# A change to a kernel

A Trainium2 kernel in Tile for eight cores. Each change is traced through the code before it is run; then its result is given, and at the end why.

## The inputs

From the reference program:

~~~python
D_MODEL = 1024
BATCH = 1
SEQ = 1024
DEPTH = 1
DEC_BATCH = 1
DEC_SEQ = 512
PAST_LEN = 128
N_HEADS_M = 4
DH_M = 256
W_M = N_HEADS_M * DH_M
CHUNK = 64
N_HEADS_A = 16
N_KV_A = 4
GROUP_A = N_HEADS_A // N_KV_A
DH_A = 64
W_A = N_HEADS_A * DH_A
Q_BLOCK = 128
GRID_W = 64
AXIS_DIM = DH_A // 2
ROPE_THETA = 10000.0
EPS = 1e-6
SPLIT_SIZES = (W_M, W_M, W_M, W_M, W_M, 4 * N_HEADS_M,
               W_A, N_KV_A * DH_A, N_KV_A * DH_A, W_A, D_MODEL, D_MODEL)
N_IN_COLS = sum(SPLIT_SIZES)
kernel_name = "hybrid_mlstm_gqa_axial_encoder"
_drawn_inputs = setup_float32
def setup_float32(seed: int = 0) -> dict:
    key = jax.random.key(0)
    ks = jax.random.split(key, 14)
    nrm = jax.random.normal
    x_prompt = nrm(ks[0], (BATCH, SEQ, D_MODEL), jnp.float32)
    x_sample = nrm(ks[1], (DEC_BATCH, DEC_SEQ, D_MODEL), jnp.float32)
    w_in = nrm(ks[2], (DEPTH, D_MODEL, N_IN_COLS), jnp.float32) * D_MODEL ** -0.5
    ib = 0.1 * nrm(ks[3], (DEPTH, 2, 1, N_HEADS_M), jnp.float32)
    fb = jnp.linspace(3.0, 6.0, N_HEADS_M, dtype=jnp.float32) + 0.1 * nrm(ks[4], (DEPTH, 2, 1, N_HEADS_M), jnp.float32)
    b_if = jnp.concatenate([ib, fb], axis=2)
    norm_pre = 1.0 + 0.05 * nrm(ks[5], (DEPTH, D_MODEL), jnp.float32)
    q_gain = 1.0 + 0.05 * nrm(ks[6], (DEPTH, DH_A), jnp.float32)
    k_gain = 1.0 + 0.05 * nrm(ks[7], (DEPTH, DH_A), jnp.float32)
    w_mo = nrm(ks[8], (DEPTH, W_M, D_MODEL), jnp.float32) * W_M ** -0.5
    w_ao = nrm(ks[9], (DEPTH, W_A, D_MODEL), jnp.float32) * W_A ** -0.5
    w_out = nrm(ks[10], (DEPTH, D_MODEL, D_MODEL), jnp.float32) * D_MODEL ** -0.5
    norm_final = 1.0 + 0.05 * nrm(ks[11], (D_MODEL,), jnp.float32)
    return {"x_prompt": x_prompt, "x_sample": x_sample, "w_in": w_in, "b_if": b_if,
            "norm_pre": norm_pre, "q_gain": q_gain, "k_gain": k_gain, "w_mo": w_mo,
            "w_ao": w_ao, "w_out": w_out, "norm_final": norm_final}
def setup_float32(seed=0):
    import zlib
    import numpy as np
    out = dict(_drawn_inputs(seed))
    spreads = {}
    factors = {'q_gain': 8.0, 'k_gain': 8.0, 'w_ao': 2.946}
    for name, (base, spread) in spreads.items():
        noise = np.random.default_rng([zlib.crc32(name.encode()), seed]).standard_normal(out[name].shape)
        drawn = base * np.exp(spread * noise) if base else spread * noise
        out[name] = __import__('jax').numpy.asarray(drawn.astype(out[name].dtype))
    for name, factor in factors.items():
        out[name] = (out[name] * factor).astype(out[name].dtype)
    return out
def setup_inputs():
    return {k: jnp.asarray(v).astype(jnp.bfloat16) for k, v in setup_float32(0).items()}
~~~

## The kernel

This version passes the check below.

~~~python
import functools
import numpy as np
from concourse import mybir, bass
from concourse.libnrt import (
    TRN2_NUM_CORES_PER_NODE as NODE,
    PhysicalAddress,
    get_dma_mask_from_physical,
    logical_to_physical_core_id,
)
from concourse.kernels.custom_comms.operand import DstId, remote_transfer
BF = mybir.dt.bfloat16
F16 = mybir.dt.float16
F32 = mybir.dt.float32
I32 = mybir.dt.int32
A = mybir.ActivationFunctionType
ALU = mybir.AluOpType
AX = mybir.AxisListType
POOL = mybir.EngineType.Pool
EPS = 1e-6
D = 1024
KT = 8
def input_shard_spec():
    head = ("core_b", "hbm")
    return {
        "x_prompt": (None, ("core_a", "core_b", "hbm"), None),
        "x_sample": (None, "core_a", None),
        "b_if": (None, None, None, head),
        "w_mo": (None, None, head),
        "w_ao": (None, None, head),
    }
@functools.cache
def _phys(par):
    return [logical_to_physical_core_id(l, par, trn_type="TRN2") for l in range(NODE)]
def _targets(arm, ranks, per):
    lg = arm.logical
    base = lg - lg % 8
    ph = _phys(arm.node_id_4 & 1)
    avail = {d: get_dma_mask_from_physical(ph[lg], ph[base + d]) for d in ranks}
    taken, out = 0, {}
    for d in sorted(ranks, key=lambda d: avail[d].bit_count()):
        e = [i for i in range(15, -1, -1) if (avail[d] & ~taken) >> i & 1][:per]
        assert len(e) == per
        m = sum(1 << i for i in e)
        taken |= m
        pa = PhysicalAddress.from_phys(ph[base + d])
        out[d] = (d, DstId(rid=pa.rid, pnc=pa.pnc), m)
    return [out[d] for d in ranks]
def _tables():
    pos = np.arange(1024)
    half = 16
    fr = (10000.0 ** (-np.arange(0, 32, 2, dtype=np.float32) / 32)).astype(np.float32)
    ar = (pos // 64).astype(np.float32)[:, None] * fr[None]
    ac = (pos % 64).astype(np.float32)[:, None] * fr[None]
    c = np.concatenate([np.cos(ar), np.cos(ar), np.cos(ac), np.cos(ac)], 1)
    s = np.concatenate([-np.sin(ar), np.sin(ar), -np.sin(ac), np.sin(ac)], 1)
    rope = np.concatenate([c, s], 1).astype(np.float16)
    i = np.arange(128)
    eye = np.eye(128, dtype=np.float32)
    tri_f = (i[:, None] <= i[None]).astype(np.float32)
    tri_b = (i[:, None] >= i[None]).astype(np.float32)
    cst = np.concatenate([eye, tri_f, tri_b, np.ones((128, 128), np.float32)], 1)
    sel = np.zeros((2, 64, 18), np.float32)
    hfv = np.zeros((2, 128, 2), np.float32)
    for hf in range(2):
        hfv[hf, :, 0] = hf
        hfv[hf, :, 1] = 1 - hf
        for d in range(3):
            row0 = (0, 32, 0 if hf else 32)[d]
            for t in range(6):
                g = hf * 4 + t if t < 4 else 8 + hf * 2 + t - 4
                sel[hf, row0 + g, d * 6 + t] = -1.0
    return rope, cst, sel, hfv
PIECES = ((512, 256, 4), (0, 256, 0), (256, 256, 2))
class Kernel:
    def __init__(self, tc, ins, outs):
        self.tc, self.nc, self.ins, self.outs = tc, tc.nc, ins, outs
    def rsqrt16(self, pool, v, n, tag):
        V = self.nc.vector
        y = pool.tile([128, n], F32, name=tag + "_y")
        z = pool.tile([128, n], F32, name=tag + "_z")
        w = pool.tile([128, n], F32, name=tag + "_w")
        t = pool.tile([128, n], F32, name=tag + "_t")
        i = pool.tile([128, n], I32, name=tag + "_i")
        V.tensor_single_scalar(i[:], v.bitcast(I32), 1, op=ALU.arith_shift_right)
        V.tensor_scalar(y[:].bitcast(I32), i[:], -1.0, float(0x5F3759DF), op0=ALU.mult, op1=ALU.add)
        for src, dst, c in ((y, z, 3.0), (z, w, 12.0)):
            if n == 1:
                V.scalar_tensor_tensor(t[:], src[:], src[:], v, op0=ALU.mult, op1=ALU.mult)
            else:
                V.tensor_tensor(t[:], src[:], src[:], op=ALU.mult)
                V.tensor_tensor(t[:], t[:], v, op=ALU.mult)
            V.scalar_tensor_tensor(dst[:], t[:], c, src[:], op0=ALU.subtract, op1=ALU.mult)
        return w
    def rpow(self, pool, ss, tag, n=1):
        G = self.nc.gpsimd
        v = pool.tile([128, n], F32, name=tag + "_v")
        r = pool.tile([128, n], F32, name=tag + "_r")
        G.tensor_scalar(v[:], ss, EPS, None, op0=ALU.add)
        G.tensor_tensor(r[:], v[:], self.mhalf[:, 0:n], op=ALU.pow)
        return r
    def run(self):
        tc, nc, ins, outs = self.tc, self.nc, self.ins, self.outs
        V, S, G, T = nc.vector, nc.scalar, nc.gpsimd, nc.tensor
        rope, cst, sel, hfv = _tables()
        rope_d = nc.inline_tensor(rope, name="rope_tab")
        cst_d = nc.inline_tensor(cst, name="cst_tab")
        id16_d = nc.inline_tensor(np.eye(128, dtype=np.float16), name="id16_tab")
        hot_d = nc.inline_tensor(np.ascontiguousarray(np.broadcast_to(np.tile(np.eye(4, dtype=np.float32), (1, 4))[:, None], (4, 128, 16))), name="hot_tab")
        hfv_d = nc.inline_tensor(hfv, name="hfv_tab")
        with (
            tc.sbuf_pool(name="const", bufs=1) as P,
            tc.sbuf_pool(name="wts", bufs=4) as WT,
            tc.sbuf_pool(name="work", bufs=2) as W,
            tc.psum_pool(name="pst", bufs=2) as PB,
            tc.psum_pool(name="pmm", bufs=2) as PM,
            tc.psum_pool(name="pacc", bufs=1) as PA,
            tc.tile_pool(name="dram", bufs=1, space=bass.MemoryType.DRAM) as DP,
        ):
            def psum(shape, dt=F32):
                return PM.tile(shape, dt, name="mm", tag="mm")
            def pmx():
                return PB.tile([128, 512], F32, name="pmx", tag="pmx")
            def pst():
                return PB.tile([128, 512], F32, name="pst", tag="pst")
            def acc(shape, dt=F32):
                return PA.tile(shape, dt, name="acc", tag="acc")
            def gt(shape, dt=F32):
                return PA.tile(shape, dt, name="gt", tag="gt")
            def pre(i, shape, dt=F32):
                return PB.tile(shape, dt, name="pre", tag=("pst", "pmx")[i % 2])
            ld = nc.sync.dma_start
            self.mhalf = P.tile([128, 2], F32, name="mhalf")
            G.memset(self.mhalf[:], -0.5)
            warm = P.tile([128, 1], F32, name="warm")
            S.activation(warm[:], self.mhalf[:, 0:1], A.Exp)
            x_sb = [W.tile([128, D], BF, name="x_sb", tag="k2", bufs=3) for _ in range(3)]
            ld(out=x_sb[0][:], in_=ins["x_prompt"][0])
            id16 = P.tile([128, 128], F16, name="id16")
            g8 = P.tile([8, 128], BF, name="g8")
            ld(out=id16[:], in_=id16_d[:, :])
            ld(out=x_sb[1][:], in_=ins["x_sample"][0, 0:128, :])
            ld(out=g8[:], in_=ins["norm_pre"][0].rearrange("(k p) -> k p", p=128))
            ld(out=x_sb[2][:], in_=ins["x_sample"][0, 128:256, :])
            pid = nc.sync.partition_id()
            h = nc.sync.snap(pid % 4)
            hf = nc.sync.snap(pid // 4)
            w_in = ins["w_in"][0].rearrange("(kt p) n -> p kt n", p=128)
            def wtile(name):
                return WT.tile([128, KT, 512], BF, name=name, tag="w")
            wA, wV, wkq, wC, wG = (wtile(n) for n in ("wA", "wV", "wkq", "wC", "wG"))
            wk, wq = wkq[:, :, 0:256], wkq[:, :, 256:512]
            ld(out=wA[:, :, 0:256], in_=w_in[:, :, bass.ds(h * 256 + 5136, 256)])
            ld(out=wA[:, :, 256:320], in_=w_in[:, :, bass.ds(h * 64 + 6160, 64)])
            ld(out=wA[:, :, 320:384], in_=w_in[:, :, bass.ds(h * 64 + 6416, 64)])
            ld(out=wA[:, :, 384:400], in_=w_in[:, :, 5120:5136])
            gains = P.tile([128, 2, 64], BF, name="gains")
            ld(out=gains[:, 0], in_=ins["q_gain"][0].partition_broadcast(128))
            ld(out=gains[:, 1], in_=ins["k_gain"][0].partition_broadcast(128))
            rp = W.tile([128, 6, 128], F16, name="rp", tag="pr")
            ld(out=rp[:, 4:6], in_=rope_d[bass.ds(hf * 256, 256), :].rearrange("(t p) d -> p t d", p=128))
            ld(out=rp[:, 0:4], in_=rope_d[bass.ds(hf * 512, 512), :].rearrange("(t p) d -> p t d", p=128))
            hot = P.tile([128, 16], F32, name="hot")
            ld(out=hot[:], in_=hot_d[bass.ds(h, 1)].rearrange("a p d -> p (a d)"))
            hfs = P.tile([128, 2], F32, name="hfs")
            ld(out=hfs[:], in_=hfv_d[bass.ds(hf, 1)].rearrange("a p d -> p (a d)"))
            bif = P.tile([128, 4], BF, name="bif")
            ld(out=bif[:], in_=ins["b_if"][0].rearrange("a b c -> (a b c)").partition_broadcast(128))
            wam = wtile("wam")
            wao, wmo = wam[:, :, 0:256], wam[:, :, 256:512]
            wout = [wtile("wout0"), wtile("wout1")]
            ident = P.tile([128, 4, 128], F32, name="ident")
            idf, trif, trib, onesm = (ident[:, i] for i in range(4))
            def late_loads():
                ld(out=wV[:, :, 0:256], in_=w_in[:, :, bass.ds(h * 256 + 2048, 256)])
                ld(out=wV[:, :, 256:512], in_=w_in[:, :, bass.ds(h * 256 + 6672, 256)])
                ld(out=ident[:], in_=cst_d[:, :].rearrange("p (a b) -> p a b", a=4))
                ld(out=wk, in_=w_in[:, :, bass.ds(h * 256 + 1024, 256)])
                ld(out=wq, in_=w_in[:, :, bass.ds(h * 256, 256)])
                ld(out=wC[:, :, 0:256], in_=w_in[:, :, bass.ds(h * 256 + 3072, 256)])
                ld(out=wC[:, :, 256:512], in_=w_in[:, :, bass.ds(h * 256 + 4096, 256)])
                ld(out=wG[:, :, 0:256], in_=w_in[:, :, bass.ds(h * 256 + 7696, 256)])
                ld(out=wG[:, :, 256:512], in_=w_in[:, :, bass.ds(h * 256 + 8720, 256)])
                ld(out=wao, in_=ins["w_ao"][0].rearrange("(kt p) n -> p kt n", p=128))
                ld(out=wmo, in_=ins["w_mo"][0].rearrange("(kt p) n -> p kt n", p=128))
                for i in range(2):
                    ld(out=wout[i][:], in_=ins["w_out"][0].rearrange("(kt p) n -> p kt n", p=128)[:, :, i * 512:(i + 1) * 512])
            kT_o = P.tile([128, 2, 768], F16, name="kT_o")
            v_o = P.tile([128, 6, 257], F16, name="v_o")
            ka_o = P.tile([65, 768], F16, name="ka_o")
            va_o = P.tile([128, 6, 65], F16, name="va_o")
            xTp = P.tile([128, 4, KT, 128], F16, name="xTp")
            fins = P.tile([128, 4, D], BF, name="fins")
            finp = P.tile([128, 7, D], BF, name="finp")
            gall = P.tile([128, 2, 24], F32, name="gall")
            gaA = [P.tile([128, 4, 2, 256], BF, name="gaA%d" % i) for i in range(3)]
            gaM = [P.tile([128, 4, 2, 256], BF, name="gaM%d" % i) for i in range(3)]
            mgr_s = P.tile([128, 4, 2, 64], BF, name="mgr_s")
            mgr_p = P.tile([128, 4, 2, 128], BF, name="mgr_p")
            G.memset(ka_o[64:65, :], 64.0)
            kT = P.tile([128, 2, 768], F16, name="kT")
            v_w = P.tile([128, 6, 257], F16, name="v_w")
            kaT = P.tile([65, 768], F16, name="kaT")
            va_w = P.tile([128, 6, 65], F16, name="va_w")
            G.memset(v_w[:, :, 256:257], 1.0)
            G.memset(va_w[:, :, 64:65], 2.0)
            G.memset(kaT[64:65, :], 64.0)
            gown = P.tile([128, 24], F32, name="gown")
            with tc.collective(
                replica_groups=[list(range(8))],
                shared_outs=[xTp[:], kT_o[:], v_o[:], ka_o[:], va_o[:], gall[:], mgr_s[:], mgr_p[:], finp[:], fins[:]] + [x[:] for x in gaA + gaM],
                sems=18,
            ) as cc:
                yo_s, yo_p = self.body(locals())
                pid_a = nc.partition_id()
            with tc.If(pid_a == 0):
                ld(out=outs[1][0, 0:64, :], in_=yo_s[0:64])
                ld(out=outs[1][0, 64:128, :], in_=fins[64:128, 0])
                ld(out=outs[1][0, 128:512, :].rearrange("(a p) d -> p a d", p=128), in_=fins[:, 1:4])
                ld(out=outs[0][0, 0:128, :], in_=yo_p[:])
                for r0, r1 in ((1, 3), (4, 5), (3, 4), (5, 6), (6, 8)):
                    ld(out=outs[0][0, r0 * 128:r1 * 128, :].rearrange("(a p) d -> p a d", p=128), in_=finp[:, r0 - 1:r1 - 1])
    def body(self, env):
        import types
        g = types.SimpleNamespace(**{k: v for k, v in env.items() if k != "self"})
        tc, nc = self.tc, self.nc
        V, S, G, T = nc.vector, nc.scalar, nc.gpsimd, nc.tensor
        P, W, cc = g.P, g.W, g.cc
        psum, pst, pmx, acc, gt, pre = g.psum, g.pst, g.pmx, g.acc, g.gt, g.pre
        mm = T.matmul
        def send(slot, src, dst, dsts, per):
            for arm in tc.SwitchCoreId([POOL], n=NODE):
                r = arm.logical % 8
                tg = _targets(arm, dsts(r), per)
                cc.remote_dma_fused([
                    remote_transfer(dst_ids=[d], dma_engine_mask=m, remote_sem=cc.sems[slot].sem, src=src(dr), dst=dst(r))
                    for dr, d, m in tg
                ])
        def got(slot, inc, buf, ns):
            cc.wait_inc(cc.sems[slot], inc, acquire=[buf], expected_ns=ns)
        pg = acc([128, 8])
        mm(pg[:], g.g8[:], g.id16[0:8, 0:8], start=True, stop=True)
        gcol = P.tile([128, 8], F32, name="gcol")
        V.tensor_copy(gcol[:], pg[:])
        def tables(c, sl, first):
            if first:
                G.tensor_scalar(gsc[:, 0, c], g.gains[:, c], 1.0 / 16, None, op0=ALU.mult)
                for f in range(2):
                    G.tensor_copy(gw[:, c, :, f], gv[:, c, :, 1 - f])
            for i in range(2):
                G.tensor_tensor(cosg[:, i, c, sl], g.rp[:, sl, i * 64:(i + 1) * 64], gsc[:, i, c].unsqueeze(1).to_broadcast([128, sl.stop - sl.start, 64]), op=ALU.mult)
        gsc = W.tile([128, 2, 2, 64], F32, name="gsc", tag="h0")
        gv = gsc[:, 0].rearrange("p c (x f d) -> p c x f d", x=2, f=2)
        gw = gsc[:, 1].rearrange("p c (x f d) -> p c x f d", x=2, f=2)
        cosg = W.tile([128, 2, 2, 6, 64], F32, name="cosg", tag="cg", bufs=1)
        group = lambda r: [r // 4 * 4 + i for i in range(4)]
        xTp = g.xTp
        xTs = P.tile([128, KT, 256], F16, name="xTs")
        ssq = W.tile([128, 3], F32, name="ssq")
        junk = W.tile([128, D], BF, name="junk", tag="sq", bufs=1)
        junk2 = W.tile([128, D], BF, name="junk2", tag="ra")
        with tc.manual_schedule(engines={POOL}):
            S.activation(junk[:], g.x_sb[0][:], A.Square, scale=1.0 / 32, accum_out=ssq[:, 0:1])
            S.activation(junk2[:], g.x_sb[1][:], A.Square, scale=1.0 / 32, accum_out=ssq[:, 1:2])
            S.activation(junk[:], g.x_sb[2][:], A.Square, scale=1.0 / 32, accum_out=ssq[:, 2:3])
            xo = W.tile([128, KT, 128], F16, name="xo", tag="rb")
            rr = [self.rpow(W, ssq[:, i:i + 1], "xr%d" % i) for i in range(3)]
            for i, dst in enumerate((xo[:], xTs[:, :, 0:128], xTs[:, :, 128:256])):
                xs = g.x_sb[i][:].bitcast(F16)
                V.tensor_scalar(xs, g.x_sb[i][:], rr[i][:], None, op0=ALU.mult)
                pt = [pre(j, [128, 4, 128], F16) for j in range(2)]
                for k in range(KT):
                    T.transpose(pt[k % 2][:, k // 2], xs[:, k * 128:(k + 1) * 128], g.id16[:])
                V.tensor_tensor(dst[:, 0:KT:2], pt[0][:], gcol[:, 0:KT:2].unsqueeze(2).to_broadcast([128, 4, 128]), op=ALU.mult)
                for k in range(1, KT, 2):
                    S.mul(dst[:, k], pt[1][:, k // 2], gcol[:, k:k + 1])
                if i == 0:
                    if True:
                        V.tensor_copy(g.wV[:, 0, 0:1], xo[:, 7, 0:1])
                if i == 0:
                    send(15, lambda d: xo[:], lambda r: xTp[:, r % 4], group, 4)
            tables(0, slice(4, 6), True)
            tables(0, slice(0, 4), False)
            tables(1, slice(0, 6), True)
        got(15, 16, xTp[:], 4000)
        g.late_loads()
        def xk(t, k):
            return xTp[:, t, k] if t < 4 else xTs[:, k, (t - 4) * 128:(t - 3) * 128]
        def feat(dst_fn, w, ncol):
            for c in range(ncol):
                for (o, n) in ((0, 512), (512, 256)):
                    ps = psum([128, 512])
                    for k in range(KT):
                        mm(ps[:, 0:n], w[:, k, c * 128:(c + 1) * 128], xTs[:, k] if o else xTp[:, :, k], start=k == 0, stop=k == KT - 1)
                    dst_fn(c, o, n, ps[:, 0:n])
        def tok(t, w, n):
            ps = psum([128, 512])
            for k in range(KT):
                mm(ps[:, 0:n], xk(t, k), w[:, k, 0:n], start=k == 0, stop=k == KT - 1)
            return ps
        qT = W.tile([65, 4, 768], F16, name="qT", tag="qg", bufs=1)
        kvg = W.tile([128, 6, 144], F32, name="kvg", tag="pr")
        def rope(src, n, a, b, c, t):
            def tab(i):
                x = cosg[:, i, c, t]
                return x if len(x.shape) == 3 else x.unsqueeze(1).to_broadcast([128, n, 64])
            V.tensor_tensor(a, src, tab(0), op=ALU.mult)
            sv = src.rearrange("p n (x f d) -> p n x f d", x=2, f=2)
            bv = b.rearrange("p n (x f d) -> p n x f d", x=2, f=2)
            s = cosg[:, 1, c, t]
            for f in range(2):
                if len(s.shape) == 3:
                    st = s.rearrange("p n (x f d) -> p n x f d", x=2, f=2)[:, :, :, f]
                else:
                    st = s.rearrange("p (x f d) -> p x f d", x=2, f=2)[:, :, f].unsqueeze(1).to_broadcast([128, n, 2, 16])
                V.tensor_tensor(bv[:, :, :, f], sv[:, :, :, 1 - f], st, op=ALU.mult)
        def rms16(sq, n, tag):
            ss = W.tile([128, n], F32, name=tag + "_ss")
            V.tensor_reduce(ss[:], sq, axis=AX.X, op=ALU.add)
            V.tensor_scalar(ss[:], ss[:], 1.0 / 64, EPS, op0=ALU.mult, op1=ALU.add)
            return self.rsqrt16(W, ss[:], n, tag)
        for t0 in (4, 0, 2):
            sq = W.tile([128, 8, 64], F32, name="sq", bufs=1)
            ra = W.tile([128, 8, 64], F32, name="ra")
            rb = W.tile([128, 8, 64], F32, name="rb")
            for u in range(2):
                t = t0 + u
                ps = tok(t, g.wA, 400)
                q = ps[:, 0:256].rearrange("p (a d) -> p a d", d=64)
                S.activation(sq[:, 4 * u:4 * u + 4], q, A.Square)
                S.copy(kvg[:, t], ps[:, 256:400])
                rope(q, 4, ra[:, 4 * u:4 * u + 4], rb[:, 4 * u:4 * u + 4], 0, t)
            rq = rms16(sq[:], 8, "rq")
            G.tensor_tensor(ra[:], ra[:], rb[:], op=ALU.add)
            qo = W.tile([128, 8, 64], F16, name="qo")
            V.tensor_tensor(qo[:], ra[:], rq[:].unsqueeze(2).to_broadcast([128, 8, 64]), op=ALU.mult)
            for u in range(2):
                pt = (acc, gt)[u]([64, 4, 128], F16)
                for a in range(4):
                    T.transpose(pt[:, a], qo[:, 4 * u + a], g.id16[:])
                S.copy(qT[0:64, :, (t0 + u) * 128:(t0 + u + 1) * 128], pt[:])
        G.tensor_copy(g.va_w[:, :, 0:64], kvg[:, :, 64:128])
        kraw = kvg[:, :, 0:64]
        ksq = W.tile([128, 6, 64], F32, name="ksq", tag="sq", bufs=1)
        S.activation(ksq[:], kraw, A.Square)
        ka = W.tile([128, 6, 64], F32, name="ka", tag="ra")
        kb = W.tile([128, 6, 64], F32, name="kb", tag="rb")
        rope(kraw, 6, ka[:], kb[:], 1, slice(0, 6))
        rk = rms16(ksq[:], 6, "rk")
        G.tensor_tensor(ka[:], ka[:], kb[:], op=ALU.add)
        ko = W.tile([128, 6, 64], F16, name="ko", tag="qo")
        V.tensor_tensor(ko[:], ka[:], rk[:].unsqueeze(2).to_broadcast([128, 6, 64]), op=ALU.mult)
        pt = gt([64, 6, 128], F16)
        for t in range(6):
            T.transpose(pt[:, t], ko[:, t], g.id16[:])
        S.copy(g.kaT[0:64, :], pt[:].rearrange("p t d -> p (t d)"))
        gsel = W.tile([128, 6, 16], F32, name="gsel", bufs=1)
        V.tensor_tensor(gsel[:], kvg[:, :, 128:144], g.hot[:].unsqueeze(1).to_broadcast([128, 6, 16]), op=ALU.mult)
        gse2 = W.tile([128, 6, 4], F32, name="gse2", bufs=1)
        V.tensor_reduce(gse2[:], gsel[:].rearrange("p t (g h) -> p t g h", h=4), axis=AX.X, op=ALU.add)
        V.tensor_tensor(g.gown[:].rearrange("p (t c) -> p t c", c=4), gse2[:], g.bif[:].unsqueeze(1).to_broadcast([128, 6, 4]), op=ALU.add)
        peer = lambda r: [r ^ 4]
        send(3, lambda d: g.kaT[0:64, :], lambda r: g.ka_o[0:64, :], peer, 8)
        got(3, 8, g.ka_o[:], 4000)
        send(4, lambda d: g.va_w[:], lambda r: g.va_o[:], peer, 8)
        got(4, 8, g.va_o[:], 5000)
        send(0, lambda d: g.gown[:], lambda r: g.gall[:, r // 4], lambda r: [r, r ^ 4], 8)
        got(0, 16, g.gall[:], 5000)
        GG = P.tile([128, 4, 12], F32, name="GG")
        for hv in range(2):
            src = g.gall[:, hv].rearrange("p (t c) -> p c t", c=4)
            V.tensor_copy(GG[:, :, hv * 4:hv * 4 + 4], src[:, :, 0:4])
            V.tensor_copy(GG[:, :, 8 + hv * 2:10 + hv * 2], src[:, :, 4:6])
        ig = GG[:, 0:4:2, :]
        fg = GG[:, 1:4:2, :]
        lf = P.tile([128, 2, 12], F32, name="lf")
        ab = W.tile([128, 2, 12], F32, name="ab")
        V.scalar_tensor_tensor(ab[:], fg, -1.0, fg, op0=ALU.mult, op1=ALU.max)
        S.activation(ab[:], ab[:], A.Exp, scale=-1.0)
        S.activation(ab[:], ab[:], A.Ln, bias=1.0)
        V.scalar_tensor_tensor(lf[:], fg, 0.0, ab[:], op0=ALU.min, op1=ALU.subtract)
        pg2 = gt([128, 2, 2, 12])
        pc, ptt = pg2[:, 0], pg2[:, 1]
        mm(pc[:, 0], g.trif, lf[:, 0], start=True, stop=True)
        mm(pc[:, 1], g.trib, lf[:, 1], start=True, stop=True)
        mm(ptt.rearrange("p a b -> p (a b)"), g.onesm, lf[:].rearrange("p a b -> p (a b)"), start=True, stop=True)
        tot = P.tile([128, 2, 12], F32, name="tot")
        V.tensor_copy(tot[:], ptt)
        inc = P.tile([128, 2, 12], F32, name="inc")
        ones12 = P.tile([128, 12], F32, name="ones12")
        V.memset(ones12[:], 1.0)
        for d in range(2):
            for (o, n) in ((0, 8), (8, 4)):
                sl = slice(o, o + n) if d == 0 else slice(o + n - 1, o - 1 if o else None, -1)
                V.tensor_tensor_scan(inc[:, d, sl], ones12[:, 0:n], tot[:, d, sl], 0.0, op0=ALU.mult, op1=ALU.add)
        V.tensor_tensor(inc[:], inc[:], tot[:], op=ALU.subtract)
        Fc = P.tile([128, 2, 12], F32, name="Fc")
        V.tensor_tensor(Fc[:], inc[:], pc, op=ALU.add)
        u = P.tile([128, 2, 32], F32, name="u")
        V.memset(u[:], 0.0)
        V.tensor_tensor(u[:, :, 0:12], ig, Fc[:], op=ALU.subtract)
        pu = gt([64, 128])
        T.transpose(pu[:], u[:].rearrange("p a b -> p (a b)"), g.idf)
        uT = W.tile([64, 128], F32, name="uT", tag="gch")
        V.tensor_copy(uT[:], pu[:])
        cmx = W.tile([64, 128], F32, name="cmx", tag="gch")
        V.memset(cmx[:], 0.0)
        V.tensor_tensor_scan(cmx[0:12, :], uT[0:12, :], uT[0:12, :], -3.0e38, op0=ALU.max, op1=ALU.max)
        V.tensor_tensor_scan(cmx[32:44, ::-1], uT[32:44, ::-1], uT[32:44, ::-1], -3.0e38, op0=ALU.max, op1=ALU.max)
        tmx = P.tile([64, 1], F32, name="tmx")
        V.memset(tmx[:], 0.0)
        V.tensor_copy(tmx[0:12, :], cmx[0:12, 127:128])
        V.tensor_copy(tmx[32:44, :], cmx[32:44, 0:1])
        pr_ = gt([1, 64])
        mm(pr_[:], tmx[:], g.idf[0:64, 0:64], start=True, stop=True)
        trow = P.tile([1, 64], F32, name="trow")
        V.tensor_copy(trow[:], pr_[:])
        crow = P.tile([1, 64], F32, name="crow")
        V.memset(crow[:], 0.0)
        for (o, n) in ((0, 8), (8, 4)):
            V.tensor_tensor_scan(crow[:, o + 1:o + n], trow[:, o:o + n - 1], trow[:, o:o + n - 1], 0.0, op0=ALU.max, op1=ALU.max)
            b0 = 32 + o
            V.tensor_tensor_scan(crow[:, b0 + n - 2:b0 - 1:-1], trow[:, b0 + n - 1:b0:-1], trow[:, b0 + n - 1:b0:-1], 0.0, op0=ALU.max, op1=ALU.max)
        pcr = gt([64, 1])
        mm(pcr[:], crow[:], g.onesm[0:1, 0:1], start=True, stop=True)
        ccol = P.tile([64, 1], F32, name="ccol")
        V.tensor_copy(ccol[:], pcr[:])
        Mr = W.tile([64, 128], F32, name="Mr", tag="gch")
        V.tensor_scalar(Mr[:], cmx[:], ccol[:], None, op0=ALU.max)
        pm = gt([128, 64])
        T.transpose(pm[:], Mr[:], g.idf[0:64, 0:64])
        mtk = P.tile([128, 2, 12], F32, name="mtk")
        V.tensor_tensor(mtk[:], pm[:].rearrange("p (a b) -> p a b", a=2)[:, :, 0:12], Fc[:], op=ALU.add)
        Mneg = W.tile([64, 128], F32, name="Mneg", tag="gch")
        V.tensor_scalar(Mneg[:], Mr[:], -1.0, None, op0=ALU.mult)
        Md = g.DP.tile([64, 128], F32, name="Md")
        g.ld(out=Md[:], in_=Mneg[:])
        NB = W.tile([128, 3, 768], F32, name="NB", tag="cg", bufs=1)
        for d, row0 in ((0, 0), (1, 32), (2, (1 - g.hf) * 32)):
            for (o, c, off, k) in ((0, 512, 0, 4), (512, 256, 8, 2)):
                g.ld(out=NB[:, d, o:o + c], in_=Md[bass.ds(row0 + off + g.hf * k, k), :].rearrange("a b -> (a b)").partition_broadcast(128))
        def own(dst, src):
            for (o, n, q) in ((0, 4, 0), (8, 2, 4)):
                df = W.tile([128, 2, 4], F32, name="own_d")
                V.tensor_tensor(df[:, :, 0:n], src[:, :, o + n:o + 2 * n], src[:, :, o:o + n], op=ALU.subtract)
                V.scalar_tensor_tensor(dst[:, :, q:q + n], df[:, :, 0:n], g.hfs[:, 0:1], src[:, :, o:o + n], op0=ALU.mult, op1=ALU.add)
        uo = P.tile([128, 2, 6], F32, name="uo")
        own(uo, u)
        mo = P.tile([128, 2, 6], F32, name="mo")
        own(mo, mtk)
        en = P.tile([128, 2, 6], F32, name="en")
        S.activation(en[:], mo[:], A.Exp, scale=-1.0)
        ux = P.tile([128, 6], F32, name="ux")
        for (o, n, q) in ((0, 4, 0), (8, 2, 4)):
            tx = W.tile([128, 4], F32, name="tx")
            V.tensor_scalar(tx[:, 0:n], u[:, 0, o:o + n], g.hfs[:, 0:1], None, op0=ALU.mult)
            V.scalar_tensor_tensor(ux[:, q:q + n], u[:, 1, o + n:o + 2 * n], g.hfs[:, 1:2], tx[:, 0:n], op0=ALU.mult, op1=ALU.add)
        keys, vals = (g.kaT, g.ka_o), (g.va_w, g.va_o)
        attU = W.tile([128, 6, 256], F16, name="attU", bufs=1)
        idb = P.tile([128, 128], BF, name="idb")
        G.tensor_copy(idb[:], g.id16[:])
        def row_max(o, n, nt, a):
            mx = W.tile([128, nt, 2], F32, name="mx%d" % nt)
            for j in range(nt):
                q = qT[0:64, a, o + j * 128:o + (j + 1) * 128]
                if n == 256:
                    ps = pmx()
                    for i in range(2):
                        mm(ps[:, i * n:(i + 1) * n], q, keys[i][0:64, o:o + n], start=True, stop=True)
                    V.reduce_max(mx[:, j, 0:1], ps[:], axis=AX.X)
                else:
                    for i in range(2):
                        ps = pmx()
                        mm(ps[:], q, keys[i][0:64, o:o + n], start=True, stop=True)
                        V.reduce_max(mx[:, j, i:i + 1], ps[:], axis=AX.X)
            nm = W.tile([128, 4], F16, name="nm")
            if n == 512:
                V.tensor_tensor(mx[:, :, 0], mx[:, :, 0], mx[:, :, 1], op=ALU.max)
            V.tensor_scalar(nm[:, 0:nt], mx[:, :, 0], -1.0 / 64, None, op0=ALU.mult)
            pt = pre(1, [128, 512], F16)
            for j in range(nt):
                T.transpose(pt[64:65, j * 128:(j + 1) * 128], nm[:, j:j + 1], g.id16[:])
            V.tensor_copy(qT[64:65, a, o:o + n], pt[64:65, 0:n])
        def attend(o, n, nt, t0, a):
            pr = W.tile([128, 8, 512], F16, name="pr", tag="pr")
            per = 512 // n
            for kp in range(2 * nt // per):
                ps = pst()
                for i in range(per):
                    kt = kp * per + i
                    src = keys[kt // nt]
                    mm(ps[:, i * n:(i + 1) * n], src[0:65, o + (kt % nt) * 128:o + (kt % nt + 1) * 128], qT[0:65, a, o:o + n], start=True, stop=True)
                S.activation(pr[:, kp * per:(kp + 1) * per, 0:n], ps[:].rearrange("p (a b) -> p a b", a=per), A.Exp, scale=0.125)
            po = acc([128, 4, 65])
            for j in range(nt):
                for kt in range(2 * nt):
                    mm(po[:, j], pr[:, kt, j * 128:(j + 1) * 128], vals[kt // nt][:, t0 + kt % nt], start=kt == 0, stop=kt == 2 * nt - 1)
            rd = W.tile([128, 4], F32, name="rd")
            V.reciprocal(rd[:, 0:nt], po[:, 0:nt, 64])
            V.tensor_tensor(attU[:, t0:t0 + nt, a * 64:(a + 1) * 64], po[:, 0:nt, 0:64], rd[:, 0:nt].unsqueeze(2).to_broadcast([128, nt, 64]), op=ALU.mult)
        todo = [(512, 256, 2, 4, a) for a in range(4)] + [(0, 512, 4, 0, a) for a in range(4)]
        row_max(*todo[0][:3], todo[0][4])
        for i, job in enumerate(todo):
            if i + 1 < len(todo):
                row_max(*todo[i + 1][:3], todo[i + 1][4])
            attend(*job)
        gateA = P.tile([128, 6, 256], F16, name="gateA")
        for t in range(6):
            ps = tok(t, g.wV, 512)
            S.copy(g.v_w[:, t, 0:256], ps[:, 0:256])
            th = W.tile([128, 256], F16, name="th", tag="thC")
            S.activation(th[:], ps[:, 256:512], A.Tanh, scale=0.5)
            tz = W.tile([128, 256], F16, name="tz", tag="tzC")
            S.copy(tz[:], ps[:, 256:512])
            G.tensor_scalar(th[:], th[:], 1.0, None, op0=ALU.add)
            G.tensor_tensor(gateA[:, t], tz[:], th[:], op=ALU.mult)
        feat(lambda c, o, n, ps: S.mul(g.kT[:, c, o:o + n], ps, 1.0 / 16), g.wk, 2)
        send(2, lambda d: g.v_w[:], lambda r: g.v_o[:], peer, 8)
        got(2, 8, g.v_o[:], 5000)
        send(1, lambda d: g.kT[:], lambda r: g.kT_o[:], peer, 8)
        got(1, 8, g.kT_o[:], 6000)
        attA = attU[:].bitcast(BF)
        aT = [P.tile([128, 2, 256], BF, name="aT%d" % i) for i in range(3)]
        def to_feat(src, dst, t0):
            pt = pre(1, [128, 2, 2, 128], BF)
            for u in range(2):
                for p in range(2):
                    T.transpose(pt[:, p, u], src[:, t0 + u, p * 128:(p + 1) * 128], idb[:])
            V.tensor_copy(dst[:].rearrange("p c (u d) -> p c u d", u=2), pt[:])
        for i, (_, _, tp) in enumerate(PIECES):
            V.tensor_tensor(attA[:, tp:tp + 2], attU[:, tp:tp + 2], gateA[:, tp:tp + 2], op=ALU.mult)
            to_feat(attA, aT[i], tp)
            send(5 + i, lambda d: aT[i][:], lambda r: g.gaA[i][:, r % 4], group, 4)
            got(5 + i, 16, g.gaA[i][:], 5000)
        xr = [W.tile([128, D], BF, name="xr0", tag="ra"), W.tile([128, D], BF, name="xr1", tag="rb")]
        nf_bc = W.tile([128, D], BF, name="nf_bc", tag="ra")
        g.ld(out=xr[0][:], in_=self.ins["x_prompt"][0])
        g.ld(out=xr[1][0:64], in_=self.ins["x_sample"][0, bass.ds(g.h * 64, 64), :])
        g.ld(out=nf_bc[:], in_=self.ins["norm_final"][:].partition_broadcast(128))
        qmT = P.tile([128, 2, 768], F16, name="qmT")
        feat(lambda c, o, n, ps: S.copy(qmT[:, c, o:o + n], ps), g.wq, 2)
        gateM = P.tile([128, 6, 256], F16, name="gateM")
        for t in (4, 5, 0, 1, 2, 3):
            ps = tok(t, g.wC, 512)
            th = W.tile([128, 512], F16, name="thC")
            S.activation(th[:], ps[:], A.Tanh, scale=0.5)
            tz = W.tile([128, 256], F16, name="tzC")
            S.copy(tz[:], ps[:, 256:512])
            V.scalar_tensor_tensor(tz[:], th[:, 256:512], 1.0, tz[:], op0=ALU.add, op1=ALU.mult)
            V.scalar_tensor_tensor(gateM[:, t], th[:, 0:256], 1.0, tz[:], op0=ALU.add, op1=ALU.mult)
        hM = gateM[:].bitcast(BF)
        mT = [P.tile([128, 2, 256], BF, name="mT%d" % i) for i in range(3)]
        for (o, n, nt, t0) in ((512, 256, 2, 4), (0, 512, 4, 0)):
            own_tag = {} if o else {"tag": "pr"}
            sdx = W.tile([128, nt, n], BF, name="sdx%d" % o, bufs=1 if o else 2, **own_tag)
            ntri = nt * (nt + 1) // 2
            sdt = W.tile([128, 2, ntri * 128], BF, name="sdt%d" % o, bufs=1 if o else 2, **own_tag)
            def tri(d, i, j0, j1):
                base = i * nt - i * (i - 1) // 2 - i if d == 0 else i * (i + 1) // 2
                return sdt[:, d, (base + j0) * 128:(base + j1) * 128]
            for i in range(nt):
                ps = pst()
                for c in range(2):
                    mm(ps[:, 0:n], g.kT[:, c, o + i * 128:o + (i + 1) * 128], qmT[:, c, o:o + n], start=c == 0, stop=c == 1)
                lo, hi = i * 128, i * 128 + 128
                df = W.tile([128, 512], BF, name="Df", tag="D", bufs=4)
                S.activation(df[:, lo:n], NB[:, 0, o + lo:o + n], A.Exp, bias=uo[:, 0, t0 + i:t0 + i + 1])
                G.affine_select(df[:, lo:hi], df[:, lo:hi], pattern=[[1, 128]], compare_op=ALU.is_ge, fill=0.0, base=0, channel_multiplier=-1)
                V.tensor_tensor(tri(0, i, i, nt), ps[:, lo:n], df[:, lo:n], op=ALU.mult)
                db = W.tile([128, 512], BF, name="Db", tag="D", bufs=4)
                S.activation(db[:, 0:hi], NB[:, 1, o:o + hi], A.Exp, bias=uo[:, 1, t0 + i:t0 + i + 1])
                G.affine_select(db[:, lo:hi], db[:, lo:hi], pattern=[[-1, 128]], compare_op=ALU.is_ge, fill=0.0, base=0, channel_multiplier=1)
                V.tensor_tensor(tri(1, i, 0, i + 1), ps[:, 0:hi], db[:, 0:hi], op=ALU.mult)
            for i in range(nt):
                ps = pst()
                for c in range(2):
                    mm(ps[:, 0:n], g.kT_o[:, c, o + i * 128:o + (i + 1) * 128], qmT[:, c, o:o + n], start=c == 0, stop=c == 1)
                dx = W.tile([128, 512], BF, name="Dx", tag="D", bufs=4)
                S.activation(dx[:, 0:n], NB[:, 2, o:o + n], A.Exp, bias=ux[:, t0 + i:t0 + i + 1])
                V.tensor_tensor(sdx[:, i], ps[:, 0:n], dx[:, 0:n], op=ALU.mult)
            for j in range(nt):
                c0 = slice(j * 128, (j + 1) * 128)
                px = pmx()[:, 0:257]
                for i in range(nt):
                    mm(px, sdx[:, i, c0], g.v_o[:, t0 + i], start=i == 0, stop=i == nt - 1)
                pd = [acc([128, 257]), gt([128, 257])]
                for d, rng in ((0, range(0, j + 1)), (1, range(j, nt))):
                    for i in rng:
                        mm(pd[d][:], tri(d, i, j, j + 1), g.v_w[:, t0 + i], start=i == rng[0], stop=i == rng[-1])
                dn = W.tile([128, 2], F32, name="dn")
                dp = W.tile([128, 2], F32, name="dp")
                for d in range(2):
                    V.tensor_copy(dp[:, d:d + 1], pd[d][:, 256:257])
                V.scalar_tensor_tensor(dn[:], g.hfs[:], px[:, 256:257], dp[:], op0=ALU.mult, op1=ALU.add)
                V.scalar_tensor_tensor(dn[:], dn[:], -1.0, dn[:], op0=ALU.mult, op1=ALU.max)
                V.tensor_tensor(dn[:], dn[:], en[:, :, t0 + j], op=ALU.max)
                rc = W.tile([128, 2], F32, name="rc")
                V.reciprocal(rc[:], dn[:])
                rx = W.tile([128, 2], F32, name="rx")
                V.tensor_tensor(rx[:], rc[:], g.hfs[:], op=ALU.mult)
                V.tensor_tensor(rx[:, 0:1], rx[:, 0:1], rx[:, 1:2], op=ALU.add)
                h0 = W.tile([128, 256], F32, name="h0")
                S.mul(h0[:], pd[0][:, 0:256], rc[:, 0:1])
                h1 = W.tile([128, 256], F32, name="h1")
                V.scalar_tensor_tensor(h1[:], pd[1][:, 0:256], rc[:, 1:2], h0[:], op0=ALU.mult, op1=ALU.add)
                h2 = h1
                V.scalar_tensor_tensor(h2[:], px[:, 0:256], rx[:, 0:1], h1[:], op0=ALU.mult, op1=ALU.add)
                V.scalar_tensor_tensor(hM[:, t0 + j], h2[:], 0.25, gateM[:, t0 + j], op0=ALU.mult, op1=ALU.mult)
                for i, (_, _, tp) in enumerate(PIECES):
                    if t0 + j == tp + 1:
                        to_feat(hM, mT[i], tp)
                        send(8 + i, lambda d: mT[i][:], lambda r: g.gaM[i][:, r % 4], group, 4)
                        got(8 + i, 16, g.gaM[i][:], 5000)
        gm = W.tile([128, 4, 768], F16, name="gm", tag="qg", bufs=1)
        feat(lambda c, o, n, ps: S.activation(gm[:, c, o:o + n], ps, A.Tanh, scale=0.5), g.wG, 4)
        def half_project(w, ga, cg, o, n, y):
            ps = psum([128, 2, 256])
            for c in range(2):
                for k in range(KT):
                    mm(ps[:, c], w[:, k, c * 128:(c + 1) * 128], ga[:, k // 2, k % 2], start=k == 0, stop=k == KT - 1)
            V.scalar_tensor_tensor(y, gm[:, cg:cg + 2, o:o + n], 1.0, ps[:], op0=ALU.add, op1=ALU.mult)
        ya = [P.tile([128, 2, 256], F16, name="ya%d" % i) for i in range(3)]
        def project(i):
            o, n, _ = PIECES[i]
            ym = W.tile([128, 2, 256], F16, name="ym")
            half_project(g.wmo, g.gaM[i], 0, o, n, ym[:])
            q = 64 if i == 0 else 128
            mg = W.tile([128, 256 // q, 2, q], BF, name="mg", bufs=3)
            V.tensor_tensor(mg[:].rearrange("p j c t -> p c j t"), ya[i][:].rearrange("p c (j t) -> p c j t", t=q), ym[:].rearrange("p c (j t) -> p c j t", t=q), op=ALU.add)
            if i == 0:
                send(11, lambda d: mg[:, d % 4], lambda r: g.mgr_s[:, r % 4], group, 4)
                got(11, 16, g.mgr_s[:], 4000)
            else:
                ranks = lambda r: [r // 4 * 4 + 2 * (i - 1) + j for j in range(2)]
                send(12, lambda d: mg[:, d % 2], lambda r: g.mgr_p[:, r % 4], ranks, 4)
        def finish(s):
            n, mgr = (128, g.mgr_p) if s == 0 else (64, g.mgr_s)
            y = W.tile([128, 2, D], F32, name="yf", tag="pr")
            yo = W.tile([128, D], BF, name="yo", tag="k2", bufs=3)
            chunks = ((0, 512), (512, 256), (768, 256))
            ss = W.tile([128, 3], F32, name="yss")
            V.memset(ss[:], 1.0)
            for i, (o, c) in enumerate(chunks):
                hs = slice(o, o + c)
                ps = pre(i, [128, 512])
                for k in range(KT):
                    mm(ps[0:n, 0:c], mgr[:, k // 2, k % 2], g.wout[o // 512][:, k, o % 512:o % 512 + c], start=k == 0, stop=k == KT - 1)
                V.scalar_tensor_tensor(y[0:n, 0, hs], ps[0:n, 0:c], 0.5, xr[s][0:n, hs], op0=ALU.mult, op1=ALU.add)
                junk = W.tile([128, D], BF, name="junk", tag="sq", bufs=1)
                S.activation(junk[0:n, hs], y[0:n, 0, hs], A.Square, scale=1.0 / 32, accum_out=ss[0:n, i:i + 1])
                V.tensor_tensor(y[0:n, 1, hs], y[0:n, 0, hs], nf_bc[0:n, hs], op=ALU.mult)
            ms = W.tile([128, 2], F32, name="ms")
            V.scalar_tensor_tensor(ms[:, 0:1], ss[:, 0:1], EPS, ss[:, 1:2], op0=ALU.add, op1=ALU.add)
            V.tensor_tensor(ms[:, 0:1], ms[:, 0:1], ss[:, 2:3], op=ALU.add)
            G.tensor_tensor(ms[:, 1:2], ms[:, 0:1], self.mhalf[:, 0:1], op=ALU.pow)
            V.tensor_scalar(yo[0:n, 0:640], y[0:n, 1, 0:640], ms[0:n, 1:2], None, op0=ALU.mult)
            S.mul(yo[0:n, 640:D], y[0:n, 1, 640:D], ms[0:n, 1:2])
            return yo
        def ship(s, yo):
            n = 128 if s == 0 else 64
            slots = {1: 14, 2: 14, 4: 14, 3: 16, 5: 16, 6: 17, 7: 17} if s == 0 else dict.fromkeys(range(1, 8), 13)
            for arm in tc.SwitchCoreId([POOL], n=NODE):
                r_ = arm.logical % 8
                if r_ == 0:
                    if s == 1:
                        cc.wait_inc(cc.sems[13], 56, acquire=[g.fins[:]])
                    else:
                        cc.wait_inc(cc.sems[14], 24, acquire=[g.finp[:, 0:2], g.finp[:, 3:4]])
                        cc.wait_inc(cc.sems[16], 16, acquire=[g.finp[:, 2:3], g.finp[:, 4:5]])
                        cc.wait_inc(cc.sems[17], 16, acquire=[g.finp[:, 5:7]])
                else:
                    (_, d, m), = _targets(arm, [0], 8)
                    dst = g.finp[:, r_ - 1] if s == 0 else g.fins[r_ % 2 * 64:r_ % 2 * 64 + 64, r_ // 2]
                    cc.remote_dma_fused([remote_transfer(dst_ids=[d], dma_engine_mask=m, remote_sem=cc.sems[slots[r_]].sem, src=yo[0:n], dst=dst)])
        def project_a(i):
            half_project(g.wao, g.gaA[i], 2, PIECES[i][0], 256, ya[i][:])
        project_a(0)
        project(0)
        project_a(1)
        project_a(2)
        yo_s = finish(1)
        project(1)
        project(2)
        got(12, 16, g.mgr_p[:], 4000)
        ship(1, yo_s)
        yo_p = finish(0)
        ship(0, yo_p)
        return yo_s, yo_p
def kernel(tc, ins, outs):
    Kernel(tc, ins, outs).run()
~~~

## The check

Each version is built for the chip and then run in the instruction-level simulator with its race detector on. The run must end, and the outputs must be finite and agree with the reference within bounds. A version can fail by a data race, a semaphore race, a deadlock, NaN or inf, wrong values, a read of memory that it has not written, or a refusal by the build. The simulator fills memory that was never written with NaN and refuses most reads of bytes that still belong to an earlier tile. Tile gives a tile its slot at its first write; tiles of one tag take their slots in the order in which the code first writes them, while other ready work may be reordered; a deadlock over slots is found when the kernel is built.

## Change 1, to the kernel above

~~~diff
--- before.py
+++ after.py
@@ -158,7 +158,6 @@
             ld(out=gains[:, 1], in_=ins["k_gain"][0].partition_broadcast(128))
             rp = W.tile([128, 6, 128], F16, name="rp", tag="pr")
             ld(out=rp[:, 4:6], in_=rope_d[bass.ds(hf * 256, 256), :].rearrange("(t p) d -> p t d", p=128))
-            ld(out=rp[:, 0:4], in_=rope_d[bass.ds(hf * 512, 512), :].rearrange("(t p) d -> p t d", p=128))
             hot = P.tile([128, 16], F32, name="hot")
             ld(out=hot[:], in_=hot_d[bass.ds(h, 1)].rearrange("a p d -> p (a d)"))
             hfs = P.tile([128, 2], F32, name="hfs")
@@ -171,6 +170,7 @@
             ident = P.tile([128, 4, 128], F32, name="ident")
             idf, trif, trib, onesm = (ident[:, i] for i in range(4))
             def late_loads():
+                ld(out=rp[:, 0:4], in_=rope_d[bass.ds(hf * 512, 512), :].rearrange("(t p) d -> p t d", p=128))
                 ld(out=wV[:, :, 0:256], in_=w_in[:, :, bass.ds(h * 256 + 2048, 256)])
                 ld(out=wV[:, :, 256:512], in_=w_in[:, :, bass.ds(h * 256 + 6672, 256)])
                 ld(out=ident[:], in_=cst_d[:, :].rearrange("p (a b) -> p a b", a=4))
@@ -258,25 +258,28 @@
         ssq = W.tile([128, 3], F32, name="ssq")
         junk = W.tile([128, D], BF, name="junk", tag="sq", bufs=1)
         junk2 = W.tile([128, D], BF, name="junk2", tag="ra")
-        with tc.manual_schedule(engines={POOL}):
+        with tc.manual_schedule(engines={POOL, mybir.EngineType.DVE}):
             S.activation(junk[:], g.x_sb[0][:], A.Square, scale=1.0 / 32, accum_out=ssq[:, 0:1])
             S.activation(junk2[:], g.x_sb[1][:], A.Square, scale=1.0 / 32, accum_out=ssq[:, 1:2])
             S.activation(junk[:], g.x_sb[2][:], A.Square, scale=1.0 / 32, accum_out=ssq[:, 2:3])
             xo = W.tile([128, KT, 128], F16, name="xo", tag="rb")
             rr = [self.rpow(W, ssq[:, i:i + 1], "xr%d" % i) for i in range(3)]
-            for i, dst in enumerate((xo[:], xTs[:, :, 0:128], xTs[:, :, 128:256])):
-                xs = g.x_sb[i][:].bitcast(F16)
-                V.tensor_scalar(xs, g.x_sb[i][:], rr[i][:], None, op0=ALU.mult)
+            dsts = (xo[:], xTs[:, :, 0:128], xTs[:, :, 128:256])
+            xs = [x[:].bitcast(F16) for x in g.x_sb]
+            def scale(i):
+                V.tensor_scalar(xs[i], g.x_sb[i][:], rr[i][:], None, op0=ALU.mult)
+            scale(0)
+            for i in range(3):
                 pt = [pre(j, [128, 4, 128], F16) for j in range(2)]
                 for k in range(KT):
-                    T.transpose(pt[k % 2][:, k // 2], xs[:, k * 128:(k + 1) * 128], g.id16[:])
-                V.tensor_tensor(dst[:, 0:KT:2], pt[0][:], gcol[:, 0:KT:2].unsqueeze(2).to_broadcast([128, 4, 128]), op=ALU.mult)
+                    T.transpose(pt[k % 2][:, k // 2], xs[i][:, k * 128:(k + 1) * 128], g.id16[:])
+                if i < 2:
+                    scale(i + 1)
+                V.tensor_tensor(dsts[i][:, 0:KT:2], pt[0][:], gcol[:, 0:KT:2].unsqueeze(2).to_broadcast([128, 4, 128]), op=ALU.mult)
                 for k in range(1, KT, 2):
-                    S.mul(dst[:, k], pt[1][:, k // 2], gcol[:, k:k + 1])
+                    S.mul(dsts[i][:, k], pt[1][:, k // 2], gcol[:, k:k + 1])
                 if i == 0:
-                    if True:
-                        V.tensor_copy(g.wV[:, 0, 0:1], xo[:, 7, 0:1])
-                if i == 0:
+                    V.tensor_copy(g.rp[:, 0, 0:1], xo[:, 6, 0:1])
                     send(15, lambda d: xo[:], lambda r: xTp[:, r % 4], group, 4)
             tables(0, slice(4, 6), True)
             tables(0, slice(0, 4), False)
@@ -298,6 +301,7 @@
                 mm(ps[:, 0:n], xk(t, k), w[:, k, 0:n], start=k == 0, stop=k == KT - 1)
             return ps
         qT = W.tile([65, 4, 768], F16, name="qT", tag="qg", bufs=1)
+        G.memset(qT[64:65], 0.0)
         kvg = W.tile([128, 6, 144], F32, name="kvg", tag="pr")
         def rope(src, n, a, b, c, t):
             def tab(i):
@@ -461,16 +465,16 @@
         def row_max(o, n, nt, a):
             mx = W.tile([128, nt, 2], F32, name="mx%d" % nt)
             for j in range(nt):
-                q = qT[0:64, a, o + j * 128:o + (j + 1) * 128]
+                q = qT[0:65, a, o + j * 128:o + (j + 1) * 128]
                 if n == 256:
                     ps = pmx()
                     for i in range(2):
-                        mm(ps[:, i * n:(i + 1) * n], q, keys[i][0:64, o:o + n], start=True, stop=True)
+                        mm(ps[:, i * n:(i + 1) * n], q, keys[i][0:65, o:o + n], start=True, stop=True)
                     V.reduce_max(mx[:, j, 0:1], ps[:], axis=AX.X)
                 else:
                     for i in range(2):
                         ps = pmx()
-                        mm(ps[:], q, keys[i][0:64, o:o + n], start=True, stop=True)
+                        mm(ps[:], q, keys[i][0:65, o:o + n], start=True, stop=True)
                         V.reduce_max(mx[:, j, i:i + 1], ps[:], axis=AX.X)
             nm = W.tile([128, 4], F16, name="nm")
             if n == 512:
@@ -612,20 +616,23 @@
                         got(8 + i, 16, g.gaM[i][:], 5000)
         gm = W.tile([128, 4, 768], F16, name="gm", tag="qg", bufs=1)
         feat(lambda c, o, n, ps: S.activation(gm[:, c, o:o + n], ps, A.Tanh, scale=0.5), g.wG, 4)
-        def half_project(w, ga, cg, o, n, y):
-            ps = psum([128, 2, 256])
+        def half_project(w, ga, cg, o, n, y, then=None):
             for c in range(2):
+                ps = psum([128, 512])
                 for k in range(KT):
-                    mm(ps[:, c], w[:, k, c * 128:(c + 1) * 128], ga[:, k // 2, k % 2], start=k == 0, stop=k == KT - 1)
-            V.scalar_tensor_tensor(y, gm[:, cg:cg + 2, o:o + n], 1.0, ps[:], op0=ALU.add, op1=ALU.mult)
+                    mm(ps[:, 0:n], w[:, k, c * 128:(c + 1) * 128], ga[:, k // 2, k % 2], start=k == 0, stop=k == KT - 1)
+                V.scalar_tensor_tensor(y[:, c], gm[:, cg + c, o:o + n], 1.0, ps[:, 0:n], op0=ALU.add, op1=ALU.mult)
+                if then:
+                    then(c)
         ya = [P.tile([128, 2, 256], F16, name="ya%d" % i) for i in range(3)]
         def project(i):
             o, n, _ = PIECES[i]
             ym = W.tile([128, 2, 256], F16, name="ym")
-            half_project(g.wmo, g.gaM[i], 0, o, n, ym[:])
             q = 64 if i == 0 else 128
             mg = W.tile([128, 256 // q, 2, q], BF, name="mg", bufs=3)
-            V.tensor_tensor(mg[:].rearrange("p j c t -> p c j t"), ya[i][:].rearrange("p c (j t) -> p c j t", t=q), ym[:].rearrange("p c (j t) -> p c j t", t=q), op=ALU.add)
+            def add(c):
+                V.tensor_tensor(mg[:, :, c], ya[i][:, c].rearrange("p (j t) -> p j t", t=q), ym[:, c].rearrange("p (j t) -> p j t", t=q), op=ALU.add)
+            half_project(g.wmo, g.gaM[i], 0, o, n, ym, add)
             if i == 0:
                 send(11, lambda d: mg[:, d % 4], lambda r: g.mgr_s[:, r % 4], group, 4)
                 got(11, 16, g.mgr_s[:], 4000)
@@ -672,7 +679,7 @@
                     dst = g.finp[:, r_ - 1] if s == 0 else g.fins[r_ % 2 * 64:r_ % 2 * 64 + 64, r_ // 2]
                     cc.remote_dma_fused([remote_transfer(dst_ids=[d], dma_engine_mask=m, remote_sem=cc.sems[slots[r_]].sem, src=yo[0:n], dst=dst)])
         def project_a(i):
-            half_project(g.wao, g.gaA[i], 2, PIECES[i][0], 256, ya[i][:])
+            half_project(g.wao, g.gaA[i], 2, PIECES[i][0], 256, ya[i])
         project_a(0)
         project(0)
         project_a(1)
~~~

### Trace

1. The diff, hunk by hunk.
   - `run`, first hunk: removes the load of `rp[:, 0:4]` from the early loads. `rp` is W, tag "pr", 2 slots, shape [128, 6, 128] F16.
   - `run`, second hunk: puts the same load first in `late_loads()`.
   - `body`, norm block: adds DVE to the manual schedule, hoists `scale(i + 1)` above the evacuation of piece i, drops the one-element write to `wV`, and adds a one-element write to `rp[:, 0, 0:1]`.
   - `qT`: adds a Pool memset of row 64 (tag "qg", 1 slot).
   - `row_max`: both operands grow from 64 to 65 rows (`qT`, `kaT`, `ka_o`).
   - `half_project`: one PSUM tile per c in tag "mm" instead of one tile for both, with a callback.
   - `project`: the add into `mg` is split by c.
   - `project_a`: passes the tile instead of an AP.

2. The moved load comes first. Names: `late_loads` closes over `ld`, `rp`, `rope_d`, `hf`, all bound in `run` before the call, so the name lookup closes. The destination is [128, 4, 128] F16, and the source is 512 rows rearranged to the same shape, as before.

3. Does anything read `rp[:, 0:4]` between its old place and its new one? `rp` is read in `tables`, through `g.rp[:, sl, i * 64:(i + 1) * 64]`. The three calls are `tables(0, slice(4, 6), True)`, `tables(0, slice(0, 4), False)` and `tables(1, slice(0, 6), True)`. All stand inside the `manual_schedule` block. After the block come `got(15, 16, xTp[:], 4000)` and then `g.late_loads()`. The hunk does not move these: the first two table calls are its closing context, and its net growth of three lines matches the next header (`-298`, `+301`), so nothing in between was moved.

4. Trips by hand.
   - First call: sl = 4:6, read by Pool at columns 0:64 (i = 0) and 64:128 (i = 1). The writer is the early `ld(out=rp[:, 4:6], ...)`, which stays. This closes.
   - Second call: sl = 0:4, i = 0 reads `rp[:, 0:4, 0:64]`, 256 F16 values per partition. The writers in program order are the new `V.tensor_copy(g.rp[:, 0, 0:1], xo[:, 6, 0:1])`, which fills one value, and nothing else. 255 of 256 are unwritten, and the one that is written holds an activation rather than a cosine. With i = 1 it reads `rp[:, 0:4, 64:128]`, of which none is written.
   - Third call: sl = 0:6 has the same gap in tiles 0 to 3.

5. Could scheduling put the load ahead of those reads? Tile takes dependencies from the order of the trace: a read traced before a write becomes write-after-read, so the late load waits for the Pool reads. Pool is also in the manual schedule, with its order kept as written. The load therefore cannot serve the reads on any schedule.

6. Could the slot hold earlier bytes that make the read harmless? `rp` is the first tile of tag "pr" in W; `kvg` comes next. The bytes are fresh, so the simulator holds NaN there. The one-element copy makes the tile own its slot, so the tile as a whole does count as written in part, and the read goes through to unwritten bytes. Were the read let through, `cosg[:, i, 0, 0:4]` would be NaN, and `rope` would carry it into `ra`, `qo` and `qT`.

7. The one-element copy itself. DVE reads `xo[:, 6, 0:1]`; k = 6 is even and is written by the DVE multiply over `dsts[0][:, 0:8:2]`, traced just before. F16 SBUF to F16 SBUF is legal. It makes the later load wait on the normalised tile, which looks like its purpose, but it does not write the table.

8. The lost `wV` write. Does anything depend on it? `wV` is filled whole by two late loads of 256 columns, and is first read in the gateA loop. The removed write only delayed the load. This closes.

9. Does the DVE order lock? Trip 0: `scale(0)` waits for Pool's `rr[0]`. The eight transposes of piece 0 then fill `pt[0]` and `pt[1]`. `scale(1)` waits for `rr[1]`, whose Pool instructions stand before the send. The evacuation of piece 0 follows. Trip 1 does the same with `scale(2)`; trip 2 has no scale, as `i < 2` fails. "pst" and "pmx" hold two slots each; piece 2's transposes wait for piece 0's evacuations, which wait for nothing later. `scale(i)` overwrites `x_sb[i]` in place after the Square has read it, since `rr[i]` comes from that Square. No cycle.

10. Row 64 in `row_max`. `qT[64:65]` is set to 0.0 over all four heads and 768 columns, from partition 64, a quadrant start. `kaT[64:65]` and `ka_o[64:65]` are set to 64.0 in `run`; the send writes only `ka_o[0:64]`. The product is 0 × 64 = 0, so the score maximum is unchanged. For job (0, 512, 4, 0, a) the read of row 64 at (a, 0:512) comes before that job's own `V.tensor_copy(qT[64:65, a, o:o + n], ...)`; the earlier (512, 256) job writes columns 512:768 only. Each region is read while still zero. This closes.

11. `half_project`. `psum([128, 512])` in F32 is 2 KiB, one bank, of which 0:256 is used, with `start` at k = 0. Each c has its own tile, so no group shares an open bank. `y[:, c]`, `gm[:, cg + c, o:o + n]` and `ps[:, 0:n]` are all [128, 256]; the VectorE op has a single PSUM input, which the Trainium skill allows (two would read zeros).

12. `project`. For i = 0, q = 64: `mg[:, :, c]` is [128, 4, 64], and both inputs rearrange 256 into (4, 64). For i = 1, 2: [128, 2, 128]. Both c are written before the send reads `mg[:, d % 4]` or `mg[:, d % 2]`. `ya[i]` is written by `project_a(i)` before. Semaphore counts are unchanged.

13. Weighing. Steps 7 to 12 close. Steps 3 to 6 do not: on every core and every schedule, Pool reads `rp[:, 0:4]` in the second `tables` call before any instruction has written it, because its load now stands in `late_loads()`, called after the block. The cause is a read of never-written memory. NaN in `cosg` is its consequence, and would be the visible form if the read itself were not reported. The forecast is a failure by the unwritten read, with NaN as second choice.

Verdict before the run: it reads memory that it has not written, or goes out of bounds (chance of passing: 3 in 100).

### Result

The version read memory that it had not written, or went out of bounds.

~~~text
concourse.bass_interp.WorkerFailure: Worker process crashed during simulation: 1 (exit code 1), 2 (exit code 1), 6 (exit code 1), 7 (exit code 1)
Worker 1 raised RuntimeError: Attempt to read data for sbuf tensor rp_142 (id: 19) accessed memory that's partially uninitialized
(The other workers' errors are in this exception's `raised`, and on stderr.)
~~~

## Trying a fix

Steps 4 and 5 of the trace found this fault: the message's sbuf tensor rp_142, partially uninitialized, is rp, whose tiles 0 to 3 Pool reads before late_loads() fills them. The load belongs after the one-element copy into rp and before the tables calls.

~~~diff
--- before.py
+++ after.py
@@ -171,5 +171,4 @@
             idf, trif, trib, onesm = (ident[:, i] for i in range(4))
             def late_loads():
-                ld(out=rp[:, 0:4], in_=rope_d[bass.ds(hf * 512, 512), :].rearrange("(t p) d -> p t d", p=128))
                 ld(out=wV[:, :, 0:256], in_=w_in[:, :, bass.ds(h * 256 + 2048, 256)])
                 ld(out=wV[:, :, 256:512], in_=w_in[:, :, bass.ds(h * 256 + 6672, 256)])
@@ -281,4 +280,5 @@
                 if i == 0:
                     V.tensor_copy(g.rp[:, 0, 0:1], xo[:, 6, 0:1])
+                    g.ld(out=g.rp[:, 0:4], in_=g.rope_d[bass.ds(g.hf * 512, 512), :].rearrange("(t p) d -> p t d", p=128))
                     send(15, lambda d: xo[:], lambda r: xTp[:, r % 4], group, 4)
             tables(0, slice(4, 6), True)
~~~

The load now precedes all reads of rp[:, 0:4] in the trace and overwrites the one element copied from xo, so the tables are whole. For its data it waits only for that DVE copy, which waits for nothing the load feeds, so no cycle appears. Space and semaphore counts are unchanged. The remaining risk is a second fault in the untested row 64, DVE order or split projection, each of which traces clean. Chance of passing: 88 in 100.

The patched version passed the check.

The run confirms the cause: with the load ahead of the reads, the failing version's other lines pass, though the patched version was not run on a chip. The patch cures the fault and gives up only the load's place in `late_loads()`. The load still waits for the one-element copy, as the change intended. The row 64, DVE order and split projection hunks passed only together, so none of them is proven alone.

## Why change 1 failed

The deciding rule is that Tile takes dependencies in the order of the code; a load traced after a read of the same bytes can only wait for it. Before the change the load stood among the early loads, ahead of the whole block, and that place alone protected the reads.

The values would be wrong on a chip too (not run): Pool would build `cosg` for four of six blocks from bytes that the table's load had not yet filled.

The trace in hindsight. The forecast was right. Steps 3 to 5 decided it, and step 4's counts hold. Step 3's count of three lines holds too: the header's offset is the running total of the diff, in which the first two hunks add -1 and +1 and the norm hunk's 25 to 28 lines give 3.

One statement in step 6 is wrong: the one-element copy does not make the tile own its slot, since the early `ld(out=rp[:, 4:6], ...)` is the first write of `rp` and gave it the slot. Step 13's "before any instruction has written it" also overlooks the one copied value that step 4 counts. Neither touches the forecast.

The result settles the doubt in step 6, whether the checker reports the read itself or a later NaN: it reports the read. Steps 7 to 12 found no second fault; the patched version keeps the lines they cover and passes.

To carry over. When a load is moved later in a Tile kernel, list every read that needs the loaded data and check that each still stands after the load in the code; a one-element write that only times the load does not fill the tile.
